# Two-layer decoder step: attention, gating, pooling, convolutional feed-forward and paged caches

A Trainium2 kernel in Tile, and a series of changes to it. Each change is traced through the code, then its result is given.

Weights stream in chunks through pool `rawp`, are split into F32R high and low halves in `wsp`, and each 128-by-128 block enters three matmuls that accumulate in one of four `psm` "mm" banks. `run` walks the blocks of a phase, calls `evac` when an output tile is complete, and calls hook n once 8 × (n + 1) blocks have been issued. The hooks hold most of the attention, gating, pooling and paged-cache work, which uses four "at" banks in `psa`, tag "p" in `pp` and 24 "u" tiles in `up`. Data dependencies and slot releases order the engines; `keep_in_program_order` additionally pins chosen instructions. Layer 0 uses softmax attention with a gated branch, layer 1 a cumulative softplus attention with pooling, and each is followed by a feed-forward with a short convolution.

## The inputs

The reference program's inputs, by name, type and shape:

~~~text
x_prompt: float32 [1, 256, 1024]
x_sample: float32 [8, 1, 1024]
cache_l0_kv: float32 [20, 128, 2, 8, 64]
cache_l1_kv: float32 [20, 128, 2, 8, 64]
page_table: int32 [8, 2]
state_l1_pool: float32 [8, 15, 512]
state_ffn_conv: float32 [2, 8, 2, 2816]
l0_norm: float32 [1024]
l0_w_in: float32 [1024, 2560]
l0_sgu_gain: float32 [512]
l0_sgu_w: float32 [4, 128, 128]
l0_sgu_b: float32 [4, 128]
l0_w_out: float32 [1024, 1024]
l1_norm: float32 [1024]
l1_w_in: float32 [1024, 2048]
l1_pool_w: float32 [4, 128, 128]
l1_pool_scale: float32 [512]
l1_w_out: float32 [1024, 1024]
ffn_norm: float32 [2, 1024]
ffn_w_gate: float32 [2, 1024, 2816]
ffn_w_up: float32 [2, 1024, 2816]
ffn_conv_w: float32 [2, 3, 2816]
ffn_conv_b: float32 [2, 2816]
ffn_w_down: float32 [2, 2816, 1024]
final_norm: float32 [1024]
~~~

## The kernel

This version passes the check below.

~~~python
from contextlib import ExitStack
import numpy as np
import concourse.bass as bass
import concourse.tile as tile
from concourse import mybir
from concourse._compat import with_exitstack
F32 = mybir.dt.float32
F32R = mybir.dt.float32r
BF16 = mybir.dt.bfloat16
I32 = mybir.dt.int32
AF = mybir.ActivationFunctionType
ALU = mybir.AluOpType
AX = mybir.AxisListType
PSUM = bass.MemoryType.PSUM
P = 128
D = 1024
KD = D // P
SEQ = 256
NS = 8
T = SEQ + NS
HD = 64
NH = 8
PAST = 256
PAGE = 128
NPG = PAST // PAGE
NPHYS = 20
DFF = 2816
NF = DFF // P
EPS = 1e-6
MMB = 4
JN = 5
KQ = 5
PINM = 8
SQL = 2
XD = (1, 2, 4, 8)
WARM = 8
YG = (2, 5)
YD = ((0, 1), (1, 2), (2, 4), (4, 6), (6, 8))
YQ = 1
SC0 = 9
SGL = 6
GG = 16
GM = 12
GV = 13.5
GN = 16.1
SQK = 5
STR = 7
SSO = 9.5
STP = 12
GT = 17
GA = 17.5
VP = 17
SAV = 18
AVS = 18.5
MSK = 4.5
KL = 0
VL = 9
SQ = 4
SMO = -0.5
VL1 = 4
SQ1 = 4.5
ZQ0 = 5
ZQ1 = 1
ZC = 1
PM = 13
ZSS = 4.75
ZSC = 6
ZSA = 13
ZSO = 14.75
NA = 4
NB_ = 0.5
NEG = -1e30
SCALE = HD ** -0.5
POOLW = (2, 4, 8, 16)
NST = 15
def _split_order(ms, ks, group):
    half = len(ks) // 2
    out = []
    head, rest = ms[:group], ms[group:]
    for part in (ks[:half], ks[half:]):
        for m in head:
            out += [(m, k) for k in part]
    for m in rest:
        out += [(m, k) for k in ks]
    return out
def _phases():
    k8 = list(range(KD))
    in0 = [(n, t) for n in ("q", "k", "bv", "bu", "v") for t in range(4)]
    q0 = [(m, k) for k in range(KQ) for m in in0[:4]] + [(m, k) for m in in0[:4] for k in range(KQ, KD)]
    in1 = [(n, t) for n in ("q", "k") for t in range(4)]
    in1 += [("u", t) for t in (3, 2, 1, 0)] + [("v", t) for t in range(4)]
    m8 = [("o", t) for t in range(8)]
    kb = [4, 5, 6, 7, 0, 1, 2, 3]
    ff = [(n, j) for j in range(NF) for n in ("g", "u")]
    kf = list(range(NF))
    ph = []
    for l, ins in enumerate((in0, in1)):
        ph.append((f"in{l}", _split_order(ins, k8, 4) if l else q0 + [(m, k) for m in in0[4:] for k in k8]))
        ph.append((f"out{l}", _split_order(m8, kb, 4)))
        ph.append((f"ff{l}", _split_order(ff, k8, 4)))
        ph.append((f"dn{l}", [(m, k) for m in m8 for k in kf]))
    return ph
_PHASES = _phases()
_NB = sum(len(o) for _, o in _PHASES)
C8 = 6
_CHUNKS = [8] * C8 + [16] * ((_NB - 8 * C8) // 16)
assert sum(_CHUNKS) == _NB
_COLS = {"in0": {"q": 0, "k": 4, "v": 8, "bu": 12, "bv": 16}, "in1": {"q": 0, "k": 4, "v": 8, "u": 12}}
def _pack_weights(w_in0, w_out0, w_in1, w_out1, gate, up, down):
    def blocks(w):
        kt, mt = w.shape[0] // P, w.shape[1] // P
        return w.reshape(kt, P, mt, P).transpose(2, 0, 1, 3).reshape(mt * kt, P, P), kt
    mats = {"in0": w_in0, "out0": w_out0, "in1": w_in1, "out1": w_out1}
    for l in range(2):
        mats[f"g{l}"], mats[f"u{l}"], mats[f"dn{l}"] = gate[l], up[l], down[l]
    base, kts, parts, n = {}, {}, [], 0
    for name, w in mats.items():
        b, kts[name] = blocks(w)
        base[name] = n
        parts.append(b)
        n += b.shape[0]
    allb = np.concatenate(parts)
    idx = []
    for ph, order in _PHASES:
        for (n_, t), k in order:
            if ph in _COLS:
                name, m = ph, _COLS[ph][n_] + t
            elif ph.startswith("ff"):
                name, m = n_ + ph[2], t
            else:
                name, m = ph, t
            idx.append(base[name] + m * kts[name] + k)
    out, o = [], 0
    for c in _CHUNKS:
        out.append(allb[np.array(idx[o:o + c])].transpose(1, 0, 2).reshape(-1))
        o += c
    return np.concatenate(out)
_VEC = {}
def _vec_layout():
    o = 0
    for n, w in (("n1", 8), ("f0", 8), ("f1", 8), ("fin", 8), ("sg", 4), ("ps", 4),
                 ("cw", 2 * 3 * NF), ("cb", 2 * NF), ("w00", 4), ("b00", 4)):
        _VEC[n] = (o, w)
        o += w
    return o
_NVEC = _vec_layout()
_CST = {}
def _consts():
    f = np.float32
    parts = []
    def add(name, a):
        full = np.zeros((P, a.shape[1]), f)
        full[: a.shape[0]] = a
        _CST[name] = (sum(x.shape[1] for x in parts), a.shape[1])
        parts.append(full)
    half = 8
    inv = (f(500000.0) ** (-(np.arange(half, dtype=f) * f(2.0) / f(16)))).astype(f)
    pos = np.concatenate([np.arange(SEQ), np.full(NS, PAST)]).astype(f)
    ang = (pos[None, :] * inv[:, None]).astype(f)
    c, s = np.cos(ang.astype(np.float64)).astype(f), np.sin(ang.astype(np.float64)).astype(f)
    C, S = np.ones((P, T), f), np.zeros((P, T), f)
    for b in (0, 64):
        C[b:b + 8], C[b + 8:b + 16] = c, c
        S[b:b + 8], S[b + 8:b + 16] = -s, s
    r = np.arange(P)
    h8 = np.arange(8)
    global _ROPE
    _ROPE = np.ascontiguousarray(np.concatenate([C, S], 1))
    add("ident", np.eye(P, dtype=f))
    add("negU", -(r[:, None] >= r[None, :]).astype(f))
    add("m0", np.where(r[None, :] > r[:, None], f(NEG), f(0)).astype(f))
    add("m1", np.where(r[:, None] >= r[None, :], f(NEG), f(0)).astype(f))
    g32, h32 = r // 32, r % 32
    used = (h32 < 2 * NS)[:, None]
    add("sm", (used & (h32[:, None] // 2 == h8[None, :])).astype(f))
    add("hs", (used & ((2 * g32 + h32 % 2)[:, None] == (np.arange(512) // 64)[None, :])).astype(f))
    add("icnt", np.concatenate([np.tile((f(1) / np.minimum(np.arange(16) + 1, w).astype(f))[None, :], (P, 1)) for w in POOLW], 1))
    return np.ascontiguousarray(np.concatenate(parts, 1))
_CST_ARR = _consts()
_INS = [
    ("w", (_NB * P * P,)), ("x", (P, KD + KD * T)), ("vec", (P, _NVEC)), ("cst", _CST_ARR.shape), ("rope", (P, 2 * T)),
    ("kt0", (NPHYS, P, 512)), ("vp0", (NPHYS, P, 512)), ("kt1", (NPHYS, P, 512)), ("vp1", (NPHYS, P, 512)),
    ("cstate", (P, 2 * NF * 2 * NS)), ("pstate", (P, 4 * NS * NST)),
    ("sguw", (P, 512)), ("sgub", (P, 512)), ("poolw", (P, 512)),
]
_OUTS = [
    ("y", (P, KD, T)), ("k0", (P, 4, T)), ("v0", (P, 4, T)), ("bvn", (P, 4, NS)),
    ("k1", (P, 4, T)), ("v1", (P, 4, T)), ("poolp", (P, 4, NST)), ("pools", (P, 4, NS, NST)),
    ("cv0", (P, NF, 10)), ("cv1", (P, NF, 10)), ("cs0", (P, NF, NS)), ("cs1", (P, NF, NS)),
]
@with_exitstack
def tile_decoder_step(ctx: ExitStack, tc: tile.TileContext, a):
    nc = tc.nc
    v, s, g, pe = nc.vector, nc.scalar, nc.gpsimd, nc.tensor
    con = ctx.enter_context(tc.tile_pool(name="con", bufs=1))
    rawp = ctx.enter_context(tc.tile_pool(name="rawp", bufs=3))
    wsp = ctx.enter_context(tc.tile_pool(name="wsp", bufs=4))
    up = ctx.enter_context(tc.tile_pool(name="up", bufs=24))
    pp = ctx.enter_context(tc.tile_pool(name="pp", bufs=4))
    sm = ctx.enter_context(tc.tile_pool(name="sm", bufs=3))
    psm = ctx.enter_context(tc.tile_pool(name="psm", bufs=MMB, space=PSUM))
    psa = ctx.enter_context(tc.tile_pool(name="psa", bufs=8 - MMB, space=PSUM))
    def f4(name, shape=(P, 4, T), dt=F32):
        return up.tile(list(shape), dt, tag="u", name=name)
    def mv(name):
        return [f4(f"{name}_{x}", dt=F32R) for x in "hl"]
    def hl(tiles, k):
        return tiles[k // 4][0][:, k % 4, :], tiles[k // 4][1][:, k % 4, :]
    def at(name):
        return psa.tile([P, 512], F32, tag="at", name=name)
    XG = con.tile([P, KD + KD * T], F32, name="XG")
    GAIN = XG[:, :KD]
    X = XG[:, KD:].rearrange("p (m t) -> p m t", t=T)
    VEC = con.tile([P, _NVEC], F32, name="VEC")
    CST = con.tile([P, _CST_ARR.shape[1]], F32, name="CST")
    PT = con.tile([1, NS * NPG], I32, name="PT")
    CSTATE = con.tile([P, 2, NF, 2, NS], F32, name="CSTATE")
    C0 = con.tile([P, 2, NF, NS], F32, name="C0")
    PALL = con.tile([P, 4, NS, 16], F32, name="PALL")
    def vec(n):
        o, w = _VEC[n]
        return VEC[:, o:o + w]
    def cst(n):
        o, w = _CST[n]
        return CST[:, o:o + w]
    chunk_of, off = {}, 0
    coff = []
    for ci, c in enumerate(_CHUNKS):
        coff.append(off)
        for t in range(off // 8, (off + c) // 8):
            chunk_of[t] = ci
        off += c
    NT = _NB // 8
    raws, splits = {}, {}
    def raw(ci):
        if ci not in raws:
            n = _CHUNKS[ci] * P
            r = rawp.tile([P, n], F32, tag="raw", name=f"raw{ci}")
            o = coff[ci] * P * P
            src = a["w"][o:o + P * n].rearrange("(p f) -> p f", p=P)
            raws[ci] = r
            if ci == 0:
                return lambda c, e: nc.sync.dma_start(r[:, c * P:e * P], src[:, c * P:e * P])
            nc.sync.dma_start(r, src)
        return raws[ci]
    LOOK = 3
    pos = [0]
    def split(t):
        for tt in range(len(splits), min(t + (LOOK if pos[0] else 0), NT - 1) + 1):
            ci = chunk_of[tt]
            for c in range(ci, min(ci + 3, len(_CHUNKS))):
                raw(c)
            o = (tt * 8 - coff[ci]) * P
            src = raws[ci][:, o:o + 8 * P]
            h = wsp.tile([P, 8 * P], F32R, tag="wh", name=f"wh{tt}")
            l = wsp.tile([P, 8 * P], F32R, tag="wl", name=f"wl{tt}")
            splits[tt] = (h, l)
            if tt == 0:
                def piece(c, e, h=h, l=l, src=src):
                    c, e = c * P, e * P
                    tc.keep_in_program_order(v.tensor_copy(h[:, c:e], src[:, c:e]))
                    tc.keep_in_program_order(v.tensor_tensor(l[:, c:e], src[:, c:e], h[:, c:e].bitcast(F32), ALU.subtract))
                return piece
            s.activation(h, src, AF.Copy)
            v.tensor_tensor(l, src, h.bitcast(F32), ALU.subtract)
        return splits[t]
    def run(order, rhs, evac, hooks=None):
        hooks = sorted((hooks or {}).items())
        n = 0
        seen, left, ps = {}, {}, {}
        for m, k in order:
            left[m] = left.get(m, 0) + 1
        for m, k in order:
            i = pos[0]
            pos[0] += 1
            h, l = split(i // 8)
            c = (i % 8) * P
            if m not in ps:
                ps[m] = psm.tile([P, 512], F32, tag="mm", name=f"mm{i}")
                first = True
            else:
                first = False
            left[m] -= 1
            o = ps[m][:, :T]
            xh, xl = rhs(m, k)
            pe.matmul(o, h[:, c:c + P], xh, start=first, stop=False)
            pe.matmul(o, h[:, c:c + P], xl, start=False, stop=False)
            pe.matmul(o, l[:, c:c + P], xh, start=False, stop=left[m] == 0)
            if left[m] == 0:
                evac(m, o)
            n += 1
            while hooks and n >= 8 * (hooks[0][0] + 1):
                for f in hooks.pop(0)[1]:
                    f()
    orders = dict(_PHASES)
    CS = f4("ropecs", (P, 2, T))
    xcut = [0] + [KD + e * T for e in XD]
    for b, e in zip(xcut, xcut[1:]):
        nc.scalar.dma_start(XG[:, b:e], a["x"][:, b:e])
    part = raw(0)
    part(0, 2)
    part(2, 4)
    part(4, 8)
    raw(1)
    raw(2)
    s.preload_act_table_set("natural_log_exp_and_others")
    warm = con.tile([P, 512], BF16, name="warm")
    v.memset(warm, 1.0)
    pw = at("warm")
    for i in range(WARM):
        tc.keep_in_program_order(pe.matmul(pw, warm[:, :P], warm, start=i == 0, stop=i == WARM - 1))
    def late(dst, src):
        tc.keep_in_program_order(nc.sync.dma_start(dst, src))
    ident = cst("ident")
    ones = con.tile([P, P], F32, name="ones")
    v.memset(ones, 1.0)
    nones = con.tile([P, P], F32, name="nones")
    v.memset(nones, -1.0)
    epst = con.tile([P, 1], F32, name="epst")
    v.memset(epst, EPS)
    def operand_tile(dst, m, src, gain, pin=False):
        h, l = dst[0][:, m % 4, :], dst[1][:, m % 4, :]
        i = s.activation(h, src, AF.Copy, scale=gain)
        j = v.scalar_tensor_tensor(l, src, gain, h.bitcast(F32), ALU.mult, ALU.subtract)
        if pin:
            tc.keep_in_program_order(i)
            tc.keep_in_program_order(j)
    class Norm:
        def __init__(self, name, two=False):
            self.name, self.two, self.last = name, two, []
            self.acc = None
        def add(self, m, pin=False):
            q = sm.tile([P, T], F32, tag="sq", name=f"sq_{self.name}{m}")
            i = s.activation(q, X[:, m, :], AF.Square)
            if pin:
                tc.keep_in_program_order(i)
            if m == KD - 1 and self.two:
                self.last.append(q)
            elif self.acc is None:
                self.acc = q
            elif m == 1:
                n = sm.tile([P, T], F32, tag="acc", name=f"acc_{self.name}", bufs=2)
                g.tensor_tensor(n, self.acc, q, ALU.add)
                self.acc = n
            else:
                g.tensor_tensor(self.acc, self.acc, q, ALU.add)
        def finish(self):
            return rstd_of([self.acc] + self.last, 1.0 / D, self.name)
    def rstd_of(parts, scale, name):
        p = at(f"ns_{name}")
        for i, x in enumerate(parts):
            pe.matmul(p[:, :T], ones, x, start=i == 0, stop=i == len(parts) - 1)
        R = sm.tile([P, T], F32, tag="R", name=f"R_{name}", bufs=2)
        s.activation(R, p[:, :T], AF.Ln, bias=epst, scale=scale)
        s.activation(R, R, AF.Exp, scale=-0.5)
        return R
    def halves(h, l, src):
        s.activation(h, src, AF.Copy)
        v.tensor_tensor(l, src, h.bitcast(F32), ALU.subtract)
    regs = []
    def page_list(cache, name):
        tiles, todo = [], []
        def load(i):
            if len(regs) <= i:
                regs.append(nc.sync.value_load(PT[0:1, i:i + 1], min_val=0, max_val=NPHYS - 1))
            if i % NPG == 0:
                tiles.append(f4(f"{name}_{i}", (P, NPG, 512)))
            late(tiles[i // NPG][:, i % NPG, :], cache[bass.ds(regs[i], 1), :, :].rearrange("o p f -> (o p) f"))
        return tiles, [lambda i=i: load(i) for i in range(NS * NPG)]
    def drip_of(todo, n):
        def f():
            for _ in range(min(n, len(todo))):
                todo.pop(0)()
        return f
    def sample_q(q4, name):
        qz = f4(f"qz_{name}", (P, 4, NS, 32))
        g.memset(qz, 0.0)
        flat = qz.rearrange("p t s c -> p t (s c)")
        for c in range(2):
            b = 64 * c
            v.tensor_copy(flat[b:b + 64, :, c::34], q4[b:b + 64, :, SEQ:T])
        return qz
    def sample_score(ps, qz, kt, seqs):
        for sq in seqs:
            for t in range(4):
                pe.matmul(ps[32 * t:32 * t + 32, :PAST].rearrange("p (g k) -> p g k", g=NPG), qz[:, t, sq, :],
                          kt[sq][:, :, t * P:(t + 1) * P], start=sq == 0, stop=sq == NS - 1, skip_group_check=True)
    def to_pz(src, fn):
        for pg in range(NPG):
            s.activation(PZ[:, pg, :, 0:NH].rearrange("p s (t c) -> p t s c", c=2),
                         src[:, pg * P:(pg + 1) * P].rearrange("p (t x) -> p t x", x=32)[:, :, :2 * NS].rearrange("p t (s c) -> p t s c", c=2), fn)
    def sample_av(msk, pz, vtiles, gr, name):
        pv = at(f"pv_{name}{gr}")
        for pg in range(NPG):
            for j in range(4):
                sq = 4 * gr + j
                pe.matmul(pv[32 * j:32 * j + 32, :], pz[:, pg, sq, :], vtiles[sq][:, pg, :],
                          start=pg == 0, stop=pg == NPG - 1)
        s.activation(msk[:, gr], pv, AF.Copy)
    def sample_av_of(st, pz, vtiles, gr, name):
        return lambda: sample_av(st["msk"], pz, vtiles, gr, name)
    def sample_out(msk, name):
        out = []
        for gr in range(2):
            po = at(f"po_{name}{gr}")
            for t in range(4):
                pe.transpose(po[:, 126 * t:126 * t + P], msk[:, gr, t * P:(t + 1) * P], ident)
            for c in range(2):
                out.append((64 * c, 4 * gr, po[64 * c:64 * c + 64, c::32].rearrange("p (t s) -> p t s", s=4)))
        return out
    PZ = con.tile([P, NPG, NS, 32], F32, name="PZ")
    g.memset(PZ, 0.0)
    def v_pair(vt, src, t, name):
        p = at(f"vtp_{name}{t}")
        for kb in range(2):
            pe.transpose(p[:, kb * P:(kb + 1) * P], src[:, kb * P:(kb + 1) * P], ident)
        s.activation(vt[:, :, t * P:(t + 1) * P], p[:, :2 * P].rearrange("p (b d) -> p b d", b=2), AF.Copy)
    def av(pav, vt, w, h):
        o = pav[64 * (h % 2):64 * (h % 2) + 64, :SEQ]
        pe.matmul(o, vt[:, 0, h * HD:(h + 1) * HD], w[:, :SEQ], start=True, stop=False)
        pe.matmul(o[:, P:], vt[:, 1, h * HD:(h + 1) * HD], w[:, SEQ:], start=False, stop=True)
    def gelu_set():
        tc.keep_in_program_order(s.preload_act_table_set("gelu_apprx_tanh_and_others"))
    def lnexp():
        tc.keep_in_program_order(s.preload_act_table_set("natural_log_exp_and_others"))
    class Hooks(dict):
        def at(self, n, f, *args):
            self.setdefault(n, []).append(lambda: f(*args))
    def conv_prep(l):
        cw = vec("cw")
        w = lambda i: cw[:, (l * 3 + i) * NF:(l * 3 + i + 1) * NF].unsqueeze(2).to_broadcast([P, NF, NS])
        t = sm.tile([P, NF, NS], F32, tag="cprep", name=f"cprep{l}", bufs=1)
        g.tensor_tensor(C0[:, l], CSTATE[:, l, :, 0, :], w(0), ALU.mult)
        g.tensor_tensor(t, CSTATE[:, l, :, 1, :], w(1), ALU.mult)
        g.tensor_tensor(C0[:, l], C0[:, l], t, ALU.add)
        nc.sync.dma_start(a[f"cs{l}"], CSTATE[:, l, :, 1, :])
    def ffn(l, xg, R, down_evac, hooks=None):
        cw, cb = vec("cw"), vec("cb")
        wc = lambda i, j: cw[:, (l * 3 + i) * NF + j:(l * 3 + i) * NF + j + 1]
        cvo = sm.tile([P, NF, 10], F32, tag="cvo", name=f"cvo{l}", bufs=1)
        act = [mv(f"a{l}_{i}") for i in range((NF + 3) // 4)]
        xn = [mv(f"xn{l}{i}") for i in range(2)]
        gain = vec(f"f{l}")
        half = {}
        def normalise(m):
            z = sm.tile([P, T], F32, tag="rz", name=f"xr{l}{m}", bufs=2)
            g.tensor_tensor(z, X[:, m, :], R, ALU.mult)
            operand_tile(xn[m // 4], m, z, gain[:, m:m + 1])
        def evac(m, o):
            n, j = m
            if n == "g":
                wk = f4(f"wk{l}_{j}", (P, 2, T))
                C = wk[:, 0, :]
                if j < JN:
                    G = wk[:, 1, :]
                    v.tensor_tensor(G, o, R, ALU.mult)
                else:
                    G = o
                s.activation(C, G, AF.Identity, scale=wc(2, j), bias=cb[:, l * NF + j:l * NF + j + 1])
                v.scalar_tensor_tensor(C[:, 1:SEQ], G[:, 0:SEQ - 1], wc(1, j), C[:, 1:SEQ], ALU.mult, ALU.add)
                v.scalar_tensor_tensor(C[:, 2:SEQ], G[:, 0:SEQ - 2], wc(0, j), C[:, 2:SEQ], ALU.mult, ALU.add)
                v.tensor_tensor(C[:, SEQ:T], C[:, SEQ:T], C0[:, l, j, :], ALU.add)
                s.activation(cvo[:, j, :], G[:, SEQ - 2:T], AF.Copy)
                s.activation(C, C, AF.Gelu_apprx_tanh)
                half[j] = wk
            else:
                wk = half.pop(j)
                C, A = wk[:, 0, :], wk[:, 1, :]
                if j < JN:
                    g.tensor_tensor(C, C, R, ALU.mult)
                v.tensor_tensor(A, o, C, ALU.mult)
                halves(*hl(act, j), A)
        hk = Hooks()
        for m in range(KD):
            hk.at(NA + NB_ * m, normalise, m)
        run(orders[f"ff{l}"], lambda m, k: hl(xg if m[1] < JN else xn, k), evac, hk)
        nc.sync.dma_start(a[f"cv{l}"], cvo)
        lnexp()
        run(orders[f"dn{l}"], lambda m, k: hl(act, k), down_evac, hooks)
    def residual(gain, name, operand=True):
        xg = [mv(f"xg_{name}{i}") for i in range(2)] if operand else None
        nrm = Norm(name, not operand)
        def evac(m, o):
            m = m[1]
            v.tensor_tensor(X[:, m, :], X[:, m, :], o, ALU.add)
            if operand:
                operand_tile(xg[m // 4], m, X[:, m, :], gain[:, m:m + 1])
            nrm.add(m)
            if not operand:
                s.activation(X[:, m, :], X[:, m, :], AF.Copy, scale=gain[:, m:m + 1])
        return xg, nrm, evac
    def pick(xg):
        return lambda m, k: hl(xg, k)
    def sub(ph, names):
        return [(m, k) for m, k in orders[ph] if m[0] in names]
    xg = [mv(f"xg_0{i}") for i in range(2)]
    nrm = Norm("n0", True)
    piece = split(0)
    pieces = [(0, 2), (2, 4), (4, 8)]
    for m in range(KD):
        if pieces:
            piece(*pieces.pop(0))
        operand_tile(xg[m // 4], m, X[:, m, :], GAIN[:, m:m + 1], pin=m < PINM)
        if m >= SQL:
            nrm.add(m - SQL, pin=m < PINM)
    for m in range(KD - SQL, KD):
        nrm.add(m)
    raw(3)
    late(CS, a["rope"].rearrange("p (c t) -> p c t", c=2))
    split(1)
    raw(4)
    late(VEC, a["vec"])
    late(PT, a["pt"])
    late(CST, a["cst"])
    R = nrm.finish()
    rope = f4("rope")
    v.tensor_tensor(rope[:, 0, :], CS[:, 0, :], R, ALU.mult)
    v.scalar_tensor_tensor(rope[:, 2, :], CS[:, 1, :], SCALE, R, ALU.mult, ALU.mult)
    v.tensor_tensor(rope[:, 1, :], CS[:, 1, :], R, ALU.mult)
    maskb0 = con.tile([P, P], BF16, name="maskb0")
    maskb1 = con.tile([P, P], BF16, name="maskb1")
    identb = con.tile([P, P], BF16, name="identb")
    def masks():
        tc.keep_in_program_order(v.tensor_copy(maskb0, cst("m0")))
        v.tensor_copy(maskb1, cst("m1"))
        v.tensor_copy(identb, ident)
    q4, k4, v4 = f4("q4"), f4("k4"), f4("v4")
    bv4, bu4 = f4("bv4"), f4("bu4")
    shuf = [(i ^ 8) if i < 16 else i for i in range(32)]
    def in0_evac(m, o):
        n, t = m
        if n in "qk":
            d = (q4 if n == "q" else k4)[:, t, :]
            z = sm.tile([P, T], F32, tag="rz", name=f"rz_{n}{t}", bufs=2)
            v.stream_shuffle(z, o, shuf)
            if n == "q":
                v.scalar_tensor_tensor(d, o, SCALE, rope[:, 0, :], ALU.mult, ALU.mult)
            else:
                v.tensor_tensor(d, o, rope[:, 0, :], ALU.mult)
            g.tensor_tensor(z, z, rope[:, 2 if n == "q" else 1, :], ALU.mult)
            v.tensor_tensor(d, d, z, ALU.add)
        else:
            v.tensor_tensor({"v": v4, "bv": bv4, "bu": bu4}[n][:, t, :], o, R, ALU.mult)
    ktiles, kload = page_list(a["kt0"], "K0")
    vtiles, vload = page_list(a["vp0"], "V0")
    st0 = {}
    vt = f4("vt0", (P, 2, 512))
    catA, catB = mv("catA0"), mv("catB0")
    def heads(t):
        return [(q4[b:b + 64, t, :], k4[b:b + 64, t, :]) for b in (0, 64)]
    def s_qk(t):
        pss, hd = [at(f"S0_{2 * t + i}") for i in range(2)], heads(t)
        for i, (ps, (qh, kh)) in enumerate(zip(pss, hd)):
            m = pe.matmul(ps[:, 0:P], qh[:, 0:P], kh[:, 0:P], start=True, stop=False, skip_group_check=True)
            if i:
                tc.keep_in_program_order(m)
        for ps, (qh, kh) in zip(pss, hd):
            tc.keep_in_program_order(pe.matmul(ps[:, P:384], qh[:, P:SEQ], kh[:, 0:SEQ], start=False, stop=False, skip_group_check=True))
        for ps in pss:
            tc.keep_in_program_order(pe.matmul(ps[:, 0:P], identb, maskb0, start=False, stop=False, skip_group_check=True))
            tc.keep_in_program_order(pe.matmul(ps[:, SEQ:384], identb, maskb0, start=False, stop=True, skip_group_check=True))
        for i, ps in enumerate(pss):
            s_soft(2 * t + i, ps)
    def s_soft(h, ps):
        st = sm.tile([P, 4], F32, tag="st", name=f"st0_{h}")
        v.tensor_reduce(st[:, 0:1], ps[:, 0:P], AX.X, ALU.max, negate=True)
        v.tensor_reduce(st[:, 1:2], ps[:, P:384], AX.X, ALU.max, negate=True)
        pr = pp.tile([P, 384], F32, tag="p", name=f"p0_{h}")
        s.activation(pr[:, 0:P], ps[:, 0:P], AF.Exp, bias=st[:, 0:1], accum_out=st[:, 2:3])
        s.activation(pr[:, P:384], ps[:, P:384], AF.Exp, bias=st[:, 1:2], accum_out=st[:, 3:4])
        v.reciprocal(st[:, 2:4], st[:, 2:4])
        s.activation(pr[:, 0:P], pr[:, 0:P], AF.Copy, scale=st[:, 2:3])
        s.activation(pr[:, P:384], pr[:, P:384], AF.Copy, scale=st[:, 3:4])
        st0["p", h] = pr
    def s_tr(h):
        pr = st0.pop(("p", h))
        if h % 2 == 0:
            st0["pT", h // 2] = f4(f"pT0_{h // 2}", (P, 2, 384))
        pt = at(f"pt0_{h}")
        for i in range(3):
            pe.transpose(pt[:, i * P:(i + 1) * P], pr[:, i * P:(i + 1) * P], ident)
        s.activation(st0["pT", h // 2][:, h % 2, :], pt[:, :384], AF.Copy)
    def s_av(t):
        w = st0.pop(("pT", t))
        pav = at(f"pav0_{t}")
        for hh in range(2):
            av(pav, vt, w[:, hh, :], 2 * t + hh)
        halves(catA[0][:, t, :SEQ], catA[1][:, t, :SEQ], pav[:, :SEQ])
    L1 = PAST + 1
    def sm_soft():
        own = sm.tile([P, 4, 32], F32, tag="own", name="own", bufs=1)
        g.memset(own, 0.0)
        for c in range(2):
            b = 64 * c
            v.tensor_tensor(own[b:b + 64, :, c:2 * NS:2], q4[b:b + 64, :, SEQ:T], k4[b:b + 64, :, SEQ:T], ALU.mult)
        pS = st0["sc"]
        for t in range(4):
            pe.matmul(pS[32 * t:32 * t + 32, PAST:L1], own[:, t, :], ones[:, 0:1], start=True, stop=True, skip_group_check=True)
        st = sm.tile([P, 2], F32, tag="sts", name="sts", bufs=1)
        v.tensor_reduce(st[:, 0:1], pS[:, :L1], AX.X, ALU.max, negate=True)
        pr = pp.tile([P, L1], F32, tag="p", name="psamp")
        s.activation(pr, pS[:, :L1], AF.Exp, bias=st[:, 0:1], accum_out=st[:, 1:2])
        v.reciprocal(st[:, 1:2], st[:, 1:2])
        v.tensor_scalar(pr, pr, st[:, 1:2], None, ALU.mult)
        ow = sm.tile([P, NS], F32, tag="ow", name="ow", bufs=1)
        v.tensor_scalar(ow, cst("sm"), pr[:, PAST:L1], None, ALU.mult)
        st0["ps"], st0["ow"] = pr, ow
    def sm_tr():
        pr = st0["ps"]
        pP = at("pP")
        for pg in range(NPG):
            pe.transpose(pP[:, pg * P:(pg + 1) * P], pr[:, pg * P:(pg + 1) * P], ident)
        to_pz(pP, AF.Copy)
        pO = at("pO")
        for t in range(4):
            pe.matmul(pO[:, t * NS:(t + 1) * NS], cst("hs")[:, t * P:(t + 1) * P], st0["ow"], start=True, stop=True)
        ob = sm.tile([P, 4, NS], F32, tag="ob", name="ob", bufs=1)
        s.activation(ob, pO[:, :4 * NS].rearrange("p (t s) -> p t s", s=NS), AF.Copy)
        st0["ob"] = ob
        st0["msk"] = f4("msk0", (P, 2, 512))
    def sm_out():
        osam = sm.tile([P, 4, NS], F32, tag="osam", name="osam", bufs=1)
        v.tensor_tensor(osam, st0["ob"], v4[:, :, SEQ:T], ALU.mult)
        for b, q, po in sample_out(st0["msk"], "l0"):
            o = osam[b:b + 64, :, q:q + 4]
            v.tensor_tensor(o, o, po, ALU.add)
        halves(catA[0][:, :, SEQ:T], catA[1][:, :, SEQ:T], osam)
    sguc = f4("sguc", (P, 2, 4, P))
    def sgu_load():
        late(sguc[:, 0], a["sguw"].rearrange("p (g t) -> p g t", t=P))
        late(sguc[:, 1], a["sgub"].rearrange("p (g t) -> p g t", t=P))
        tril = sm.tile([P, P], F32, tag="tril", name="tril", bufs=1)
        v.tensor_scalar(tril, cst("m0"), 0.0, None, ALU.is_lt)
        v.tensor_tensor(tril, tril, ident, ALU.add)
        g.tensor_tensor(sguc[:, 0], sguc[:, 0], tril.unsqueeze(1).to_broadcast([P, 4, P]), ALU.mult)
    def sum4(e, t4, name):
        acc = sm.tile([P, T], F32, tag="acc", name=name, bufs=2)
        e.tensor_tensor(acc, t4[:, 0, :], t4[:, 1, :], ALU.add)
        e.tensor_tensor(acc, acc, t4[:, 2, :], ALU.add)
        e.tensor_tensor(acc, acc, t4[:, 3, :], ALU.add)
        return acc
    SUM1, SUM2 = v, g
    def gm_mean():
        s.activation(bv4, bv4, AF.Gelu_apprx_tanh)
        st0["acc"] = sum4(SUM1, bv4, "bsum")
    def gm_var():
        pmu = at("pmu")
        pe.matmul(pmu[:, :T], ones, st0["acc"], start=True, stop=True)
        mu = sm.tile([P, T], F32, tag="sq", name="mu")
        s.activation(mu, pmu[:, :T], AF.Copy, scale=1.0 / 512)
        v.tensor_tensor(bv4, bv4, mu.unsqueeze(1).to_broadcast([P, 4, T]), ALU.subtract)
        sq4 = f4("sq4")
        s.activation(sq4, bv4, AF.Square)
        st0["acc"] = sum4(SUM2, sq4, "bsq")
    def gm_norm():
        lnexp()
        Rb = rstd_of([st0["acc"]], 1.0 / 512, "sgu")
        for t in range(4):
            v.scalar_tensor_tensor(bv4[:, t, :], bv4[:, t, :], vec("sg")[:, t:t + 1], Rb, ALU.mult, ALU.mult)
        nc.sync.dma_start(a["bvn"], bv4[:, :, SEQ:T])
        st0["vgt"] = f4("vgt", (P, 2, 512))
    def gm_tr(t):
        v_pair(st0["vgt"], bv4[:, t, :], t, "sgu")
    def gm_gate(t):
        pf = at(f"pf{t}")
        for c in range(2):
            pe.matmul(pf[:, c * P:(c + 1) * P], st0["vgt"][:, c, t * P:(t + 1) * P], sguc[:, 0, t, :], start=True, stop=True)
        v.tensor_tensor(bv4[:, t, :SEQ].rearrange("p (c t) -> p c t", c=2), pf[:, :SEQ].rearrange("p (c t) -> p c t", c=2),
                        sguc[:, 1, t, :].unsqueeze(1).to_broadcast([P, 2, P]), ALU.add)
        g.tensor_scalar(bv4[:, t, SEQ:T], bv4[:, t, SEQ:T], vec("w00")[:, t:t + 1], vec("b00")[:, t:t + 1], ALU.mult, ALU.add)
        g.tensor_tensor(bu4[:, t, :], bu4[:, t, :], bv4[:, t, :], ALU.mult)
        halves(catB[0][:, t, :], catB[1][:, t, :], bu4[:, t, :])
    def gm_gelu():
        s.activation(bu4, bu4, AF.Gelu_apprx_tanh)
    hk = Hooks()
    for n in range(8):
        hk.at(KL + n, drip_of(kload, 2))
        hk.at(VL + n, drip_of(vload, 2))
    def sm_q():
        st0["qz"] = sample_q(q4, "l0")
    def sm_score():
        st0["sc"] = at("sc0")
        sample_score(st0["sc"], st0["qz"], ktiles, range(NS))
    hk.at(SQ, sm_q)
    hk.at(SC0, sm_score)
    hk.at(SGL, sgu_load)
    hk.at(MSK, masks)
    hk.at(GG, gm_gelu)
    hk.at(GM, gm_mean)
    hk.at(GV, gm_var)
    hk.at(GN, gm_norm)
    for t in range(4):
        hk.at(SQK + t, s_qk, t)
    for h in range(NH):
        hk.at(STR + h // 2, s_tr, h)
    hk.at(SSO, sm_soft)
    hk.at(STP, sm_tr)
    hk.at(17, lambda: nc.sync.dma_start(a["k0"], k4))
    for t in range(4):
        hk.at(GT, gm_tr, t)
        hk.at(GA, gm_gate, t)
    for t in range(3):
        hk.at(VP + t, lambda t=t: v_pair(vt, v4[:, t, :], t, "v0"))
        hk.at(SAV + t, s_av, t) if t < 2 else None
    hk.at(AVS, sample_av_of(st0, PZ, vtiles, 0, "l0"))
    hk.at(AVS, sample_av_of(st0, PZ, vtiles, 1, "l0"))
    hk.at(19, s_av, 2)
    run(orders["in0"], pick(xg), in0_evac, hk)
    nc.sync.dma_start(a["v0"], v4)
    hk = Hooks()
    hk.at(-0.5, lambda: v_pair(vt, v4[:, 3, :], 3, "v0"))
    hk.at(SMO, sm_out)
    hk.at(0, s_av, 3)
    late(CSTATE, a["cstate"].rearrange("p (l j i s) -> p l j i s", l=2, j=NF, i=2))
    for l in range(2):
        conv_prep(l)
    xg, nrm, evac = residual(vec("f0"), "f0")
    run(orders["out0"], pick([catA, catB]), evac, hk)
    R = nrm.finish()
    gelu_set()
    xg1, nrm1, evac = residual(vec("n1"), "n1")
    ktiles, kload = page_list(a["kt1"], "K1")
    vtiles, vload = page_list(a["vp1"], "V1")
    hk = Hooks()
    for n in range(8):
        hk.at(n, drip_of(kload, 2))
    ffn(0, xg, R, evac, hk)
    late(PALL[:, :, :, 0:NST], a["pstate"].rearrange("p (g s i) -> p g s i", g=4, s=NS))
    xg, R = xg1, nrm1.finish()
    q4, k4, v4 = f4("q4b"), f4("k4b"), f4("v4b")
    vt = f4("vt1", (P, 2, 512))
    catA, catB = mv("catA1"), mv("catB1")
    pw = f4("pw", (P, 4, P))
    late(pw, a["poolw"].rearrange("p (g d) -> p g d", d=P))
    plp = sm.tile([P, 4, NST], F32, tag="plp", name="plp", bufs=1)
    icnt = cst("icnt").rearrange("p (g i) -> p g i", g=4)
    st1 = {}
    negU = con.tile([P, P], F32R, name="negU")
    v.tensor_copy(negU, cst("negU"))
    nonesr = con.tile([P, P], F32R, name="nonesr")
    v.tensor_copy(nonesr, nones)
    def softplus(e, z):
        s.activation(e, z, AF.Abs)
        s.activation(e, e, AF.Exp, scale=-1.0)
        s.activation(e, e, AF.Ln, bias=1.0)
        v.scalar_tensor_tensor(e, z, 0.0, e, ALU.max, ALU.add)
    def z_qk(t):
        pss = [at(f"Z1_{2 * t + i}") for i in range(2)]
        hd = [(q4[b:b + 64, t, :], k4[b:b + 64, t, :]) for b in (0, 64)]
        for i, (ps, (qh, kh)) in enumerate(zip(pss, hd)):
            m = pe.matmul(ps[:, 0:SEQ], kh[:, 0:P], qh[:, 0:SEQ], start=True, stop=False, skip_group_check=True)
            if i:
                tc.keep_in_program_order(m)
        for ps, (qh, kh) in zip(pss, hd):
            tc.keep_in_program_order(pe.matmul(ps[:, SEQ:384], kh[:, P:SEQ], qh[:, P:SEQ], start=False, stop=False, skip_group_check=True))
        for ps in pss:
            tc.keep_in_program_order(pe.matmul(ps[:, 0:P], identb, maskb1, start=False, stop=False, skip_group_check=True))
            tc.keep_in_program_order(pe.matmul(ps[:, SEQ:384], identb, maskb1, start=False, stop=False, skip_group_check=True))
        for i, ps in enumerate(pss):
            L = pp.tile([P, 384], F32, tag="p", name=f"L1_{2 * t + i}")
            softplus(L, ps[:, :384])
            st1["z", 2 * t + i] = (ps, L)
    def z_cum(h):
        ps, L = st1.pop(("z", h))
        if h % 2 == 0:
            st1["w", h // 2] = f4(f"w1_{h // 2}", (P, 2, 384))
        lh = pp.tile([P, 384], F32R, tag="ph", name=f"Lh_{h}", bufs=2)
        ll = pp.tile([P, 384], F32R, tag="pl", name=f"Ll_{h}", bufs=2)
        halves(lh, ll, L)
        for x in (lh, ll):
            pe.matmul(ps[:, 0:384], negU, x, start=False, stop=False, skip_group_check=True)
            pe.matmul(ps[:, P:SEQ], nonesr, x[:, SEQ:384], start=False, stop=x is ll, skip_group_check=True)
        s.activation(st1["w", h // 2][:, h % 2, :], ps[:, :384], AF.Exp)
    def z_av(t):
        w = st1.pop(("w", t))
        pav = at(f"pav1_{t}")
        for hh in range(2):
            av(pav, vt, w[:, hh, :], 2 * t + hh)
        halves(catA[0][:, t, :SEQ], catA[1][:, t, :SEQ], pav[:, :SEQ])
    def zs_score():
        ps = at("sc1")
        sample_score(ps, sample_q(q4, "l1"), ktiles, range(NS))
        z = st1["zs"] = pp.tile([P, PAST], F32, tag="p", name="zs")
        s.activation(z, ps[:, :PAST], AF.Copy)
    def zs_soft():
        z = st1["zs"]
        pc = at("pc")
        for pg in range(NPG):
            pe.matmul(pc[:, pg * P:(pg + 1) * P], z[:, pg * P:(pg + 1) * P], ident, start=pg == 0, stop=False, skip_group_check=True)
        L = pp.tile([P, PAST], F32, tag="p", name="L1s")
        softplus(L, pc[:, :PAST])
        st1["Ls"] = pc, L
    def zs_cum():
        pc, L = st1["Ls"]
        pe.matmul(pc[:, :PAST], cst("negU"), L, start=False, stop=False, skip_group_check=True)
        pe.matmul(pc[:, :P], nones, L[:, P:PAST], start=False, stop=True, skip_group_check=True)
        to_pz(pc, AF.Exp)
        st1["msk"] = f4("msk1", (P, 2, 512))
    def zs_out():
        osam = sm.tile([P, 4, NS], F32, tag="osam", name="osam1", bufs=1)
        for b, q, po in sample_out(st1["msk"], "l1"):
            v.tensor_copy(osam[b:b + 64, :, q:q + 4], po)
        halves(catA[0][:, :, SEQ:T], catA[1][:, :, SEQ:T], osam)
    def pool_sum(t, o):
        W = POOLW[t]
        PW = 16
        wk = f4(f"pool{t}", (P, 816))
        U, A, B = wk[:, 0:272], wk[:, 272:544], wk[:, 544:816]
        for z in (U, A, B):
            g.memset(z[:, 0:PW], 0.0)
        v.tensor_tensor(U[:, PW:], o[:, :SEQ], R[:, :SEQ], ALU.mult)
        v.tensor_tensor(PALL[:, t, :, NST], o[:, SEQ:T], R[:, SEQ:T], ALU.mult)
        g.tensor_copy(plp[:, t, :], U[:, PW + SEQ - NST:])
        src, w, bufs = U, 1, [A, B]
        while w < W:
            d = bufs.pop(0)
            bufs.append(d)
            v.tensor_tensor(d[:, PW:], src[:, PW:], src[:, PW - w:272 - w], ALU.add)
            src = d
            w *= 2
        pl = sm.tile([P, T], F32, tag="rz", name=f"pl{t}", bufs=2)
        v.scalar_tensor_tensor(pl[:, :SEQ], src[:, PW:], 1.0 / W, U[:, PW:], ALU.mult, ALU.subtract)
        hd = sm.tile([P, 16], F32, tag="hd", name=f"hd{t}", bufs=2)
        v.tensor_tensor(hd[:, :W], src[:, PW:PW + W], icnt[:, t, :W], ALU.mult)
        v.tensor_tensor(pl[:, :W], hd[:, :W], U[:, PW:PW + W], ALU.subtract)
        ss = sm.tile([P, NS], F32, tag="ss", name=f"ss{t}", bufs=2)
        v.tensor_reduce(ss, PALL[:, t, :, 16 - W:16], AX.X, ALU.add)
        v.scalar_tensor_tensor(pl[:, SEQ:T], ss, 1.0 / W, PALL[:, t, :, NST], ALU.mult, ALU.subtract)
        st1["pl", t] = pl
    def pool_mix(t):
        pm = at(f"pm{t}")
        pe.matmul(pm[:, :T], pw[:, t, :], st1.pop(("pl", t)), start=True, stop=True)
        hh, ll = catB[0][:, t, :], catB[1][:, t, :]
        gs = vec("ps")[:, t:t + 1]
        s.activation(hh, pm[:, :T], AF.Copy, scale=gs)
        v.scalar_tensor_tensor(ll, pm[:, :T], gs, hh.bitcast(F32), ALU.mult, ALU.subtract)
    def in1_evac(m, o):
        n, t = m
        if n == "q":
            v.scalar_tensor_tensor(q4[:, t, :], o, SCALE, R, ALU.mult, ALU.mult)
        elif n == "u":
            pool_sum(t, o)
        else:
            v.tensor_tensor((k4 if n == "k" else v4)[:, t, :], o, R, ALU.mult)
    hk = Hooks()
    for n in range(8):
        hk.at(VL1 + n, drip_of(vload, 2))
    hk.at(SQ1, zs_score)
    for t in range(4):
        hk.at(ZQ0 + 2 * ZQ1 * t, z_qk, t)
        for h in (2 * t, 2 * t + 1):
            hk.at(ZQ0 + ZQ1 * h + ZC, z_cum, h)
    hk.at(8, lambda: nc.sync.dma_start(a["k1"], k4))
    for t in range(4):
        hk.at(PM - t, pool_mix, t)
    for t in range(3):
        hk.at(13 + t, lambda t=t: v_pair(vt, v4[:, t, :], t, "v1"))
    hk.at(14, z_av, 0)
    hk.at(15, z_av, 1)
    hk.at(15, z_av, 2)
    hk.at(ZSS, zs_soft)
    hk.at(ZSC, zs_cum)
    hk.at(ZSA, sample_av_of(st1, PZ, vtiles, 0, "l1"))
    hk.at(ZSA + 1, sample_av_of(st1, PZ, vtiles, 1, "l1"))
    hk.at(ZSO, zs_out)
    run(orders["in1"], pick(xg), in1_evac, hk)
    nc.sync.dma_start(a["v1"], v4)
    hk = Hooks()
    hk.at(-0.5, lambda: v_pair(vt, v4[:, 3, :], 3, "v1"))
    hk.at(0, z_av, 3)
    nc.sync.dma_start(a["poolp"], plp)
    nc.sync.dma_start(a["pools"], PALL[:, :, :, 1:16])
    xg, nrm, evac = residual(vec("f1"), "f1")
    run(orders["out1"], pick([catA, catB]), evac, hk)
    R = nrm.finish()
    gelu_set()
    _, nrm, evac = residual(vec("fin"), "fin", operand=False)
    ffn(1, xg, R, evac)
    R = nrm.finish()
    for m in range(KD):
        (g if m in YG else v).tensor_tensor(X[:, m, :], X[:, m, :], R, ALU.mult)
    for i, (m, e) in enumerate(YD):
        (s if YQ and i % 2 else nc.sync).dma_start(a["y"][:, m:e, :], X[:, m:e, :])
def _lay(inp):
    f = {n: np.asarray(x) for n, x in inp.items()}
    x = np.concatenate([f["x_prompt"].reshape(SEQ, D), f["x_sample"].reshape(NS, D)])
    col = lambda w: w.reshape(-1, P).T
    kt = lambda c: c[:, :, 0].reshape(NPHYS, P, 4, P).transpose(0, 3, 2, 1).reshape(NPHYS, P, 512)
    vecs = {"n1": col(f["l1_norm"]), "f0": col(f["ffn_norm"][0]), "f1": col(f["ffn_norm"][1]),
            "fin": col(f["final_norm"]), "sg": col(f["l0_sgu_gain"]), "ps": col(f["l1_pool_scale"]),
            "cw": col(f["ffn_conv_w"].reshape(-1)), "cb": col(f["ffn_conv_b"].reshape(-1)),
            "w00": np.tile(f["l0_sgu_w"][:, 0, 0][None, :], (P, 1)), "b00": np.tile(f["l0_sgu_b"][:, 0][None, :], (P, 1))}
    return {
        "w": _pack_weights(f["l0_w_in"], f["l0_w_out"], f["l1_w_in"], f["l1_w_out"], f["ffn_w_gate"], f["ffn_w_up"], f["ffn_w_down"]),
        "x": np.concatenate([col(f["l0_norm"]), x.T.reshape(KD, P, T).transpose(1, 0, 2).reshape(P, KD * T)], 1),
        "vec": np.concatenate([vecs[n] for n in _VEC], 1),
        "cst": _CST_ARR,
        "rope": _ROPE,
        "kt0": kt(f["cache_l0_kv"]), "vp0": f["cache_l0_kv"][:, :, 1].reshape(NPHYS, P, 512),
        "kt1": kt(f["cache_l1_kv"]), "vp1": f["cache_l1_kv"][:, :, 1].reshape(NPHYS, P, 512),
        "pt": f["page_table"].reshape(1, NS * NPG),
        "cstate": f["state_ffn_conv"].reshape(2, NS, 2, NF, P).transpose(4, 0, 3, 2, 1).reshape(P, -1),
        "pstate": f["state_l1_pool"].reshape(NS, NST, 4, P).transpose(3, 2, 0, 1).reshape(P, -1),
        "sguw": f["l0_sgu_w"].transpose(2, 0, 1).reshape(P, 512),
        "sgub": np.tile(f["l0_sgu_b"].reshape(1, 512), (P, 1)),
        "poolw": f["l1_pool_w"].transpose(1, 0, 2).reshape(P, 512),
    }
def kernel(**inputs):
    import concourse.bacc as _bacc
    from concourse.bass_utils import run_bass_kernel_spmd as _run
    nc = _bacc.Bacc("TRN2", target_bir_lowering=False, num_devices=1)
    lay = _lay(inputs)
    arrays, aps = {}, {}
    for n, arr in lay.items():
        arr = np.ascontiguousarray(arr)
        arrays["in_" + n] = arr
        aps[n] = nc.dram_tensor("in_" + n, arr.shape, mybir.dt.from_np(arr.dtype), kind="ExternalInput").ap()
    for n, shape in _OUTS:
        aps[n] = nc.dram_tensor("out_" + n, shape, F32, kind="ExternalOutput").ap()
    with tile.TileContext(nc, schedule_with_timeline_sim=True) as tc:
        tile_decoder_step(tc, aps)
    r = _run(nc, [arrays], core_ids=[0])
    o = {n: np.asarray(r.results[0]["out_" + n]) for n, _ in _OUTS}
    y = o["y"].transpose(2, 1, 0).reshape(T, D)
    def kv(k, w):
        st = np.stack([o[k].transpose(2, 1, 0).reshape(T, NH, HD), o[w].transpose(2, 1, 0).reshape(T, NH, HD)], 1)
        return st[None, :SEQ], st[SEQ:, None]
    kv0p, kv0s = kv("k0", "v0")
    kv1p, kv1s = kv("k1", "v1")
    bvn = o["bvn"].transpose(2, 1, 0).reshape(NS, 1, 512)
    poolp = o["poolp"].transpose(2, 1, 0).reshape(1, NST, 512)
    pools = o["pools"].transpose(2, 3, 1, 0).reshape(NS, NST, 512)
    cvp, cvs = [], []
    for l in range(2):
        cv = o[f"cv{l}"].transpose(2, 1, 0).reshape(10, DFF)
        cs = o[f"cs{l}"].transpose(2, 1, 0).reshape(NS, DFF)
        cvp.append(cv[None, 0:2])
        cvs.append(np.stack([cs, cv[2:10]], 1))
    out = (y[None, :SEQ], y[SEQ:, None], kv0p, kv0s, bvn, kv1p, kv1s, poolp, pools, np.stack(cvp), np.stack(cvs))
    return tuple(np.ascontiguousarray(z) for z in out)
~~~

## The check

Each version is built for the chip and then run in the instruction-level simulator with its race detector on. The run must end, and the outputs must be finite and agree with the reference within bounds. A version can fail by a data race (a PSUM bank conflict among them), a semaphore race, a deadlock, NaN or inf, wrong values, a read of memory that it has not written, or a refusal by the build. The simulator fills memory that was never written with NaN and refuses most reads of bytes that still belong to an earlier tile. Tile gives a tile its slot at its first write; tiles of one tag take their slots in the order in which the code first writes them, while other ready work may be reordered; a deadlock over slots is found when the kernel is built.

## Change 1, to the kernel above

~~~diff
--- before.py
+++ after.py
@@ -196,7 +196,7 @@
     rawp = ctx.enter_context(tc.tile_pool(name="rawp", bufs=3))
     wsp = ctx.enter_context(tc.tile_pool(name="wsp", bufs=4))
     up = ctx.enter_context(tc.tile_pool(name="up", bufs=24))
-    pp = ctx.enter_context(tc.tile_pool(name="pp", bufs=4))
+    pp = ctx.enter_context(tc.tile_pool(name="pp", bufs=6))
     sm = ctx.enter_context(tc.tile_pool(name="sm", bufs=3))
     psm = ctx.enter_context(tc.tile_pool(name="psm", bufs=MMB, space=PSUM))
     psa = ctx.enter_context(tc.tile_pool(name="psa", bufs=8 - MMB, space=PSUM))
@@ -735,10 +735,6 @@
     plp = sm.tile([P, 4, NST], F32, tag="plp", name="plp", bufs=1)
     icnt = cst("icnt").rearrange("p (g i) -> p g i", g=4)
     st1 = {}
-    negU = con.tile([P, P], F32R, name="negU")
-    v.tensor_copy(negU, cst("negU"))
-    nonesr = con.tile([P, P], F32R, name="nonesr")
-    v.tensor_copy(nonesr, nones)
     def softplus(e, z):
         s.activation(e, z, AF.Abs)
         s.activation(e, e, AF.Exp, scale=-1.0)
@@ -764,12 +760,8 @@
         ps, L = st1.pop(("z", h))
         if h % 2 == 0:
             st1["w", h // 2] = f4(f"w1_{h // 2}", (P, 2, 384))
-        lh = pp.tile([P, 384], F32R, tag="ph", name=f"Lh_{h}", bufs=2)
-        ll = pp.tile([P, 384], F32R, tag="pl", name=f"Ll_{h}", bufs=2)
-        halves(lh, ll, L)
-        for x in (lh, ll):
-            pe.matmul(ps[:, 0:384], negU, x, start=False, stop=False, skip_group_check=True)
-            pe.matmul(ps[:, P:SEQ], nonesr, x[:, SEQ:384], start=False, stop=x is ll, skip_group_check=True)
+        pe.matmul(ps[:, 0:384], cst("negU"), L, start=False, stop=False, skip_group_check=True)
+        pe.matmul(ps[:, P:SEQ], nones, L[:, SEQ:384], start=False, stop=True, skip_group_check=True)
         s.activation(st1["w", h // 2][:, h % 2, :], ps[:, :384], AF.Exp)
     def z_av(t):
         w = st1.pop(("w", t))
~~~

The change feeds z_cum's cumulative-sum matmuls plain F32 operands, cst("negU"), nones and L, in place of the split F32R tiles, and gives pool pp six buffers. Two things are to be checked: whether each L keeps its tag "p" slot until both matmuls have read it, and whether those matmuls add every needed term onto the scores in ps before the Exp reads it.

`L` is first written by the Abs in `softplus`, and its last readers are now the two matmuls of `z_cum(h)`. A slot is released only after every accessor of its tile, so `L` stays until both have read it. `z_qk(t)` stands at hook 5 + 2t, `z_cum(2t)` at 6 + 2t, and `z_cum(2t + 1)` at 7 + 2t ahead of the next `z_qk`. Two `L1_` tiles and `L1s` thus need three of six slots, and 6 × 1,536 bytes replace the 8 × 1,536 of tags "p", "ph" and "pl".

`z_qk` has written columns 0 to 383 of `ps`, so their written-bits are set and `start=False` adds, as the Trainium skill's PSUM page states. `cst("negU")` subtracts the sum over keys r >= c inside each key block, on all 384 columns. `nones` subtracts key block 1, `L[:, SEQ:384]`, from `ps[:, P:SEQ]`, where key block 0 meets queries 128 to 255. `softplus` reads `ps` to finish `L`, the matmuls read `L`, and the Exp reads what both wrote.

Verdict: it passes the check.

Result: the version passed the check.

## Change 2, to the kernel above

~~~diff
--- before.py
+++ after.py
@@ -517,12 +517,16 @@
     v.tensor_tensor(rope[:, 0, :], CS[:, 0, :], R, ALU.mult)
     v.scalar_tensor_tensor(rope[:, 2, :], CS[:, 1, :], SCALE, R, ALU.mult, ALU.mult)
     v.tensor_tensor(rope[:, 1, :], CS[:, 1, :], R, ALU.mult)
-    maskb0 = con.tile([P, P], BF16, name="maskb0")
-    maskb1 = con.tile([P, P], BF16, name="maskb1")
+    maskb0 = con.tile([P, 384], BF16, name="maskb0")
+    maskb1 = con.tile([P, 384], BF16, name="maskb1")
     identb = con.tile([P, P], BF16, name="identb")
     def masks():
-        tc.keep_in_program_order(v.tensor_copy(maskb0, cst("m0")))
-        v.tensor_copy(maskb1, cst("m1"))
+        tc.keep_in_program_order(v.tensor_copy(maskb0[:, 0:P], cst("m0")))
+        v.tensor_copy(maskb0[:, SEQ:384], cst("m0"))
+        v.tensor_copy(maskb1[:, 0:P], cst("m1"))
+        v.tensor_copy(maskb1[:, SEQ:384], cst("m1"))
+        for mk in (maskb0, maskb1):
+            g.memset(mk[:, P:SEQ], 0.0)
         v.tensor_copy(identb, ident)
     q4, k4, v4 = f4("q4"), f4("k4"), f4("v4")
     bv4, bu4 = f4("bv4"), f4("bu4")
@@ -550,15 +554,12 @@
         return [(q4[b:b + 64, t, :], k4[b:b + 64, t, :]) for b in (0, 64)]
     def s_qk(t):
         pss, hd = [at(f"S0_{2 * t + i}") for i in range(2)], heads(t)
-        for i, (ps, (qh, kh)) in enumerate(zip(pss, hd)):
-            m = pe.matmul(ps[:, 0:P], qh[:, 0:P], kh[:, 0:P], start=True, stop=False, skip_group_check=True)
-            if i:
-                tc.keep_in_program_order(m)
+        for ps in pss:
+            pe.matmul(ps[:, :384], identb, maskb0, start=True, stop=False, skip_group_check=True)
         for ps, (qh, kh) in zip(pss, hd):
-            tc.keep_in_program_order(pe.matmul(ps[:, P:384], qh[:, P:SEQ], kh[:, 0:SEQ], start=False, stop=False, skip_group_check=True))
-        for ps in pss:
-            tc.keep_in_program_order(pe.matmul(ps[:, 0:P], identb, maskb0, start=False, stop=False, skip_group_check=True))
-            tc.keep_in_program_order(pe.matmul(ps[:, SEQ:384], identb, maskb0, start=False, stop=True, skip_group_check=True))
+            tc.keep_in_program_order(pe.matmul(ps[:, 0:P], qh[:, 0:P], kh[:, 0:P], start=False, stop=False, skip_group_check=True))
+        for ps, (qh, kh) in zip(pss, hd):
+            tc.keep_in_program_order(pe.matmul(ps[:, P:384], qh[:, P:SEQ], kh[:, 0:SEQ], start=False, stop=True, skip_group_check=True))
         for i, ps in enumerate(pss):
             s_soft(2 * t + i, ps)
     def s_soft(h, ps):
@@ -747,15 +748,12 @@
     def z_qk(t):
         pss = [at(f"Z1_{2 * t + i}") for i in range(2)]
         hd = [(q4[b:b + 64, t, :], k4[b:b + 64, t, :]) for b in (0, 64)]
-        for i, (ps, (qh, kh)) in enumerate(zip(pss, hd)):
-            m = pe.matmul(ps[:, 0:SEQ], kh[:, 0:P], qh[:, 0:SEQ], start=True, stop=False, skip_group_check=True)
-            if i:
-                tc.keep_in_program_order(m)
+        for ps in pss:
+            pe.matmul(ps[:, :384], identb, maskb1, start=True, stop=False, skip_group_check=True)
+        for ps, (qh, kh) in zip(pss, hd):
+            tc.keep_in_program_order(pe.matmul(ps[:, 0:SEQ], kh[:, 0:P], qh[:, 0:SEQ], start=False, stop=False, skip_group_check=True))
         for ps, (qh, kh) in zip(pss, hd):
             tc.keep_in_program_order(pe.matmul(ps[:, SEQ:384], kh[:, P:SEQ], qh[:, P:SEQ], start=False, stop=False, skip_group_check=True))
-        for ps in pss:
-            tc.keep_in_program_order(pe.matmul(ps[:, 0:P], identb, maskb1, start=False, stop=False, skip_group_check=True))
-            tc.keep_in_program_order(pe.matmul(ps[:, SEQ:384], identb, maskb1, start=False, stop=False, skip_group_check=True))
         for i, ps in enumerate(pss):
             L = pp.tile([P, 384], F32, tag="p", name=f"L1_{2 * t + i}")
             softplus(L, ps[:, :384])
~~~

The change opens each score bank in s_qk and z_qk with one 384-column mask matmul, widens maskb0 and maskb1 with a zero middle, and adds the scores afterwards. Two things are to be checked: whether the mask matmul sets all 384 columns from fully written masks before any score accumulates, and whether the unpinned opening matmuls take their "at" slots without blocking the tiles that must free them.

`masks` writes each mask in three pieces: columns 0 to 127 and 256 to 383 by `v.tensor_copy`, the middle by `g.memset(mk[:, P:SEQ], 0.0)`. It stands at hook 4.5, before `s_qk(0)` at 5, and the opening matmul reads all 384 columns, so it waits for all three writers. Its `start=True` clears the bank's bits and writes 1,536 of 2,048 bytes. The score matmuls overlap those columns, so they follow it and add.

Tag "at" has four slots, taken in code order: S0_0 to S0_5, pt0_0, pt0_1, S0_6, S0_7, pt0_2, pt0_3. Early openings can give S0_0 to S0_3 all four, and each leaves through its own scores and `s_soft` into p0_0 to p0_3. S0_4 and S0_5 then leave two slots for pt0_0 and pt0_1, which free p0_0 and p0_1 for p0_4 and p0_5. S0_6 and S0_7 leave two for pt0_2 and pt0_3. Z1_0 stands behind `sc1` and `pc`, and `z_cum` frees a Z1 bank without taking an "at" slot.

Verdict: it passes the check.

Result: the version passed the check.

## Change 3, on top of change 1

~~~diff
--- before.py
+++ after.py
@@ -63,8 +63,8 @@
 ZQ1 = 1
 ZC = 1
 PM = 13
-ZSS = 4.75
-ZSC = 6
+ZSS = 11
+ZSC = 12
 ZSA = 13
 ZSO = 14.75
 NA = 4
@@ -170,6 +170,8 @@
     add("negU", -(r[:, None] >= r[None, :]).astype(f))
     add("m0", np.where(r[None, :] > r[:, None], f(NEG), f(0)).astype(f))
     add("m1", np.where(r[:, None] >= r[None, :], f(NEG), f(0)).astype(f))
+    add("bm", (r[:, None] % 32 == h8[None, :]).astype(f))
+    add("selS", np.concatenate([(r[:, None] // 32 + 4 * g == h8[None, :]) for g in range(2)], 1).astype(f))
     g32, h32 = r // 32, r % 32
     used = (h32 < 2 * NS)[:, None]
     add("sm", (used & (h32[:, None] // 2 == h8[None, :])).astype(f))
~~~

The change moves zs_soft and zs_cum to hooks 11 and 12 and adds two constants, bm and selS, to the CST array. Two things are to be checked: whether the longer-lived zs fits with L1s and the L1_ tiles in the six tag "p" slots, and whether pc finds an "at" slot and to_pz fills PZ before sample_av reads it.

`zs` is written at hook 4.5 and read by `zs_soft`, now at 11, so it keeps one of six "p" slots while L1_0 to L1_7 pass. `z_cum(2t + 1)` shares hook 7 + 2t with the next `z_qk` and stands ahead of it, and its matmuls free an `L1_` tile without taking a "p" slot. Five slots therefore turn over for them. At hook 11 `zs`, L1_6, L1_7 and `L1s` make four of six. `bm` and `selS` add 24 columns, 96 bytes, and `cst` finds every name through `_CST`.

`sc1` is free once `zs` has been copied from it. In tag "at", `pc` is first written behind Z1_6, Z1_7 and `pm2`, as the fourth of four. Z1_4 and Z1_5 leave after the Exp of `z_cum(4)` and `z_cum(5)`, which do not need `pc`. `zs_cum` at hook 12 runs `to_pz(pc, AF.Exp)`; `sample_av` at 13 and 14 reads the `PZ` so written, whose columns 8 to 31 keep the zeros of `g.memset(PZ, 0.0)`.

Verdict: it passes the check.

Result: the version passed the check.

## Change 4, on top of change 3

~~~diff
--- before.py
+++ after.py
@@ -37,7 +37,8 @@
 YG = (2, 5)
 YD = ((0, 1), (1, 2), (2, 4), (4, 6), (6, 8))
 YQ = 1
-SC0 = 9
+SC0 = 6.5
+SC1 = 9
 SGL = 6
 GG = 16
 GM = 12
@@ -170,8 +171,6 @@
     add("negU", -(r[:, None] >= r[None, :]).astype(f))
     add("m0", np.where(r[None, :] > r[:, None], f(NEG), f(0)).astype(f))
     add("m1", np.where(r[:, None] >= r[None, :], f(NEG), f(0)).astype(f))
-    add("bm", (r[:, None] % 32 == h8[None, :]).astype(f))
-    add("selS", np.concatenate([(r[:, None] // 32 + 4 * g == h8[None, :]) for g in range(2)], 1).astype(f))
     g32, h32 = r // 32, r % 32
     used = (h32 < 2 * NS)[:, None]
     add("sm", (used & (h32[:, None] // 2 == h8[None, :])).astype(f))
@@ -550,17 +549,19 @@
     catA, catB = mv("catA0"), mv("catB0")
     def heads(t):
         return [(q4[b:b + 64, t, :], k4[b:b + 64, t, :]) for b in (0, 64)]
+    def behind(ins):
+        for i in ins[1:]:
+            tc.keep_in_program_order(i)
     def s_qk(t):
         pss, hd = [at(f"S0_{2 * t + i}") for i in range(2)], heads(t)
-        for i, (ps, (qh, kh)) in enumerate(zip(pss, hd)):
-            m = pe.matmul(ps[:, 0:P], qh[:, 0:P], kh[:, 0:P], start=True, stop=False, skip_group_check=True)
-            if i:
-                tc.keep_in_program_order(m)
-        for ps, (qh, kh) in zip(pss, hd):
-            tc.keep_in_program_order(pe.matmul(ps[:, P:384], qh[:, P:SEQ], kh[:, 0:SEQ], start=False, stop=False, skip_group_check=True))
+        ins = [pe.matmul(ps[:, 0:P], qh[:, 0:P], kh[:, 0:P], start=True, stop=False, skip_group_check=True)
+               for ps, (qh, kh) in zip(pss, hd)]
+        ins += [pe.matmul(ps[:, P:384], qh[:, P:SEQ], kh[:, 0:SEQ], start=False, stop=False, skip_group_check=True)
+                for ps, (qh, kh) in zip(pss, hd)]
         for ps in pss:
-            tc.keep_in_program_order(pe.matmul(ps[:, 0:P], identb, maskb0, start=False, stop=False, skip_group_check=True))
-            tc.keep_in_program_order(pe.matmul(ps[:, SEQ:384], identb, maskb0, start=False, stop=True, skip_group_check=True))
+            ins.append(pe.matmul(ps[:, 0:P], identb, maskb0, start=False, stop=False, skip_group_check=True))
+            ins.append(pe.matmul(ps[:, SEQ:384], identb, maskb0, start=False, stop=True, skip_group_check=True))
+        behind(ins)
         for i, ps in enumerate(pss):
             s_soft(2 * t + i, ps)
     def s_soft(h, ps):
@@ -680,11 +681,13 @@
         hk.at(VL + n, drip_of(vload, 2))
     def sm_q():
         st0["qz"] = sample_q(q4, "l0")
-    def sm_score():
-        st0["sc"] = at("sc0")
-        sample_score(st0["sc"], st0["qz"], ktiles, range(NS))
+    def sm_score(i):
+        if i == 0:
+            st0["sc"] = at("sc0")
+        sample_score(st0["sc"], st0["qz"], ktiles, range(4 * i, 4 * i + 4))
     hk.at(SQ, sm_q)
-    hk.at(SC0, sm_score)
+    hk.at(SC0, sm_score, 0)
+    hk.at(SC1, sm_score, 1)
     hk.at(SGL, sgu_load)
     hk.at(MSK, masks)
     hk.at(GG, gm_gelu)
@@ -745,15 +748,14 @@
     def z_qk(t):
         pss = [at(f"Z1_{2 * t + i}") for i in range(2)]
         hd = [(q4[b:b + 64, t, :], k4[b:b + 64, t, :]) for b in (0, 64)]
-        for i, (ps, (qh, kh)) in enumerate(zip(pss, hd)):
-            m = pe.matmul(ps[:, 0:SEQ], kh[:, 0:P], qh[:, 0:SEQ], start=True, stop=False, skip_group_check=True)
-            if i:
-                tc.keep_in_program_order(m)
-        for ps, (qh, kh) in zip(pss, hd):
-            tc.keep_in_program_order(pe.matmul(ps[:, SEQ:384], kh[:, P:SEQ], qh[:, P:SEQ], start=False, stop=False, skip_group_check=True))
+        ins = [pe.matmul(ps[:, 0:SEQ], kh[:, 0:P], qh[:, 0:SEQ], start=True, stop=False, skip_group_check=True)
+               for ps, (qh, kh) in zip(pss, hd)]
+        ins += [pe.matmul(ps[:, SEQ:384], kh[:, P:SEQ], qh[:, P:SEQ], start=False, stop=False, skip_group_check=True)
+                for ps, (qh, kh) in zip(pss, hd)]
         for ps in pss:
-            tc.keep_in_program_order(pe.matmul(ps[:, 0:P], identb, maskb1, start=False, stop=False, skip_group_check=True))
-            tc.keep_in_program_order(pe.matmul(ps[:, SEQ:384], identb, maskb1, start=False, stop=False, skip_group_check=True))
+            ins.append(pe.matmul(ps[:, 0:P], identb, maskb1, start=False, stop=False, skip_group_check=True))
+            ins.append(pe.matmul(ps[:, SEQ:384], identb, maskb1, start=False, stop=False, skip_group_check=True))
+        behind(ins)
         for i, ps in enumerate(pss):
             L = pp.tile([P, 384], F32, tag="p", name=f"L1_{2 * t + i}")
             softplus(L, ps[:, :384])
~~~

The change splits sm_score into halves at hooks 6.5 and 9, pins the s_qk and z_qk matmuls through behind, and drops the constants bm and selS. Two things are to be checked: whether the second half accumulates in sc0 without disturbing the first and completes before sm_soft, and whether four "at" slots suffice while sc0 is held across the S0_ and pt0_ tiles.

`start=sq == 0` opens each 32-partition quadrant of `sc0` in the first call only, at n = 60. The second call, `range(4 * i, 4 * i + 4)` with i = 1, adds to the same 256 columns at hook 9, before `sm_soft` at 9.5. In tag "at", `sc0` stands between S0_3 and S0_4; S0_4, S0_5 and pt0_0 take the other three slots, and six "p" slots let the S0_ tiles leave. Both places hold by count.

`behind(ins)`, however, is called when the tensor engine already holds all eight matmuls of `s_qk(0)`. `keep_in_program_order` gets only the instruction and here places it behind the last matmul that its engine holds at the call, so `ins[3]` goes behind `ins[7]`. `ins[7]` adds a mask to columns 256 to 383 that `ins[3]` writes, so it needs `ins[3]` first. The circle is closed.

Without `s_soft`, `s_tr(0)` at n = 64 never writes pT0_0, and `bv4`, due at n = 72, waits its turn in tag "u". Four bv tiles fill the four "mm" slots, the first bu tile waits, and "wh" and "raw" fill behind it. `z_qk` repeats the fault in layer 1, later in the code.

Verdict: it deadlocks.

Result: the version deadlocked.

~~~text
DeadlockException: Deadlock detected!
Tile mm96_1017 (needed by I-1018, InstMatmult from kernel.py::287) is waiting for a slot of tag 'mm' of pool 'psm' (bufs=4); all of that tag's slots are held by mm64_791, mm72_862, mm80_922, mm88_984.
Tile raw14_1143 (needed by I-1144, InstDMACopy from kernel.py::245) is waiting for a slot of tag 'raw' of pool 'rawp' (bufs=3); all of that tag's slots are held by raw11_856, raw12_978, raw13_1064.
Tile wh16_1066 (needed by I-1068, InstActivation from kernel.py::265) is waiting for a slot of tag 'wh' of pool 'wsp' (bufs=4); all of that tag's slots are held by wh12_858, wh13_918, wh14_980, wh15_1013.
If the tiles on a line above must be live at the same time, raise bufs= for their tag or give some of them another tag.
  line 916, in kernel: with tile.TileContext(nc, schedule_with_timeline_sim=True) as tc:
~~~
